# A change to a kernel

A Trainium2 kernel in raw Bass. Each change is traced through the code before it is run; then its result is given, and at the end why.

## The inputs

From the reference program:

~~~python
D_MODEL = 2048
BATCH = 1
SEQ = 512
DEPTH = 1
N_MIXERS = 3
D_INNER = D_MODEL
DIFF_HEADS = 8
DIFF_QK_DIM = D_INNER // (2 * DIFF_HEADS)
DIFF_V_DIM = 2 * DIFF_QK_DIM
MOBA_HEADS = 16
MOBA_HEAD_DIM = D_INNER // MOBA_HEADS
MOBA_BLOCK = 256
MOBA_TOPK = 3
MOBA_Q_CHUNK = 32
FOX_HEADS = 16
FOX_HEAD_DIM = D_INNER // FOX_HEADS
FORGET_W_SCALE = 0.1
FORGET_B_MIN = 2.0
FORGET_B_MAX = 5.0
REL_BUCKETS = 32
REL_MAX_DIST = 128
REL_HEADS = 16
Q_BLOCK = 128
LN_EPS = 1e-5
RMS_EPS = 1e-5
NEG = -1e30
DN_ALPHA = (2.0 * DEPTH) ** 0.25
DN_BETA = (8.0 * DEPTH) ** -0.25
kernel_name = "hybrid_diff_moba_fox_deepnorm"
~~~

The reference program's inputs, by name, type and shape:

~~~text
x: float32 [1, 512, 2048]
rel_bias: float32 [32, 16]
w_in_0: float32 [2048, 8192]
lam_q1_0: float32 [128]
lam_k1_0: float32 [128]
lam_q2_0: float32 [128]
lam_k2_0: float32 [128]
subln_g_0: float32 [256]
w_out_0: float32 [2048, 2048]
ln_g_0: float32 [2048]
ln_b_0: float32 [2048]
w_in_1: float32 [2048, 8192]
w_out_1: float32 [2048, 2048]
ln_g_1: float32 [2048]
ln_b_1: float32 [2048]
w_in_2: float32 [2048, 8208]
b_f_2: float32 [16]
w_out_2: float32 [2048, 2048]
ln_g_2: float32 [2048]
ln_b_2: float32 [2048]
w_in_3: float32 [2048, 8192]
lam_q1_3: float32 [128]
lam_k1_3: float32 [128]
lam_q2_3: float32 [128]
lam_k2_3: float32 [128]
subln_g_3: float32 [256]
w_out_3: float32 [2048, 2048]
ln_g_3: float32 [2048]
ln_b_3: float32 [2048]
~~~

## The kernel

This version passes the check below. Parts that the changes do not touch are left out, as marked.

~~~python
from contextlib import ExitStack
import math
import concourse.bass as bass
import numpy as np
from concourse import mybir
ALU = mybir.AluOpType
ACT = mybir.ActivationFunctionType
F32 = mybir.dt.float32
F32R = mybir.dt.float32r
P = 128
SEQ = 512
D = 2048
PAIRS = 8
PW = D // PAIRS
HD = PW // 2
ST = SEQ // P
XK = 2
KT = D // P
# ... lines 19 to 24 stand in the diff
RING = 4
LEAD = RING - 1
NC = 512
CHUNKS = D // NC
OK = QE // NC
# ... lines 30 to 33 left out
SCALE = float(HD) ** -0.5
LAM_INIT = 0.8 - 0.6 * math.exp(-0.3 * 0)
ALPHA = 2.0 ** 0.25
EPS = 1e-5
MASKED = -1e30
LOWEST = -3.0e38
def diff_layer(nc, x, rel_bias, lam_q1, lam_k1, lam_q2, lam_k2, subln_g, ln_g, ln_b, x_cols, w_in_tiles,
               w_out_tiles, out):
    with ExitStack() as ctx:
        def sb(name, shape, dt=F32):
            return ctx.enter_context(nc.sbuf_tensor(name, shape, dt))
        def sem(name):
            return ctx.enter_context(nc.semaphore(name))
        xg_split = sb("xg_split", [P, 2, KT, SEQ], F32R)
# ... lines 48 to 54 left out
        qT = operands[:, 0:2 * QE].rearrange("p (l h s) -> p l h s", l=2, h=2)
        kT = operands[:, 2 * QE:4 * QE].rearrange("p (l h s) -> p l h s", l=2, h=2)
        v = operands[:, 4 * QE:6 * QE].rearrange("p (l t e) -> p l t e", l=2, t=ST)
        aT = operands[:, 6 * QE:8 * QE].rearrange("p (b l s) -> p b l s", b=2, l=2)
        w_late = operands[:].rearrange("p (q l e) -> p q l e", q=4, l=2)
        g_early = operands[:, 0:4 * QE].rearrange("p (l k s) -> p l k s", l=2, k=EARLY)
        scratch = sb("scratch", [P, 2 * D])
        logits = scratch[:, 0:1024].rearrange("p (h s) -> p h s", h=2)
# ... lines 63 to 75 stand in the diff
        lam_exp = sb("lam_exp", [P, 2])
        lam_diff = sb("lam_diff", [P, 1])
        neg_lam = sb("neg_lam", [P, 1])
        sub_raw = sb("sub_raw", [P, 2])
        sub_g = sb("sub_g", [P, 2])
# ... lines 81 to 84 left out
        inv_sum = sb("inv_sum", [P, ST, 2])
# ... lines 86 to 89 left out
        o_scale = sb("o_scale", [P, ST])
        stats = sb("stats", [P, ST, CHUNKS, 6])
        mean_var = sb("mean_var", [P, ST, 2])
        var_eps = sb("var_eps", [P, ST])
        r_std = sb("r_std", [P, ST])
        shift = sb("shift", [P, ST])
        line_dram = nc.dram_tensor("bias_lines", (16, BIAS_W), F32, kind="Internal")
        bias_dram = nc.dram_tensor("bias_by_distance", (16, P, BIAS_W), F32, kind="Internal")
        proj = ctx.enter_context(nc.psum_tensor("proj", [P, 4, 512], F32))
        att = ctx.enter_context(nc.psum_tensor("att", [P, 4, 512], F32))
# ... lines 100 to 105 stand in the diff
        sub_loaded = sem("sub_loaded")
        table_loaded = sem("table_loaded")
# ... lines 108 to 111 left out
        ln_loaded = sem("ln_loaded")
# ... lines 113 to 123 left out
        xT_hi = sem("xT_hi")
        xT_ready = sem("xT_ready")
# ... lines 126 to 134 stand in the diff
        scores_done = sem("scores_done")
        tile_begun = sem("tile_begun")
# ... lines 137 to 142 left out
        aT_done = sem("aT_done")
        aT_hi = sem("aT_hi")
        aT_ready = sem("aT_ready")
        av_done = sem("av_done")
        sq_ready = sem("sq_ready")
# ... lines 148 to 154 stand in the diff
        g_split = sem("g_split")
        tile_done = sem("tile_done")
        r_ready = sem("r_ready")
        stats_ready = sem("stats_ready")
        mv_ready = sem("mv_ready")
        var_ready = sem("var_ready")
        r_std_ready = sem("r_std_ready")
        shift_ready = sem("shift_ready")
        act_normed = sem("act_normed")
# ... lines 164 to 177 stand in the diff
            return w_split[:, c, part, FIRST[i].start * PW:FIRST[i].stop * PW]
        def first_raw(i, c):
            return w_raw[:, c, FIRST[i].start * PW:FIRST[i].stop * PW]
        def split_view(n_static, part):
            return w_split[:, ring(n_static), part]
# ... lines 183 to 195 left out
        def _(sp):
            def load_x(i):
                tiles = X_UNITS[i]
                sp.dma_start(x_raw[:, tiles], x_cols[:, tiles]).then_inc(x_loaded[i], 16)
            def load_first(i, c, done):
                rows = w_in_tiles[c * QK * P:c * QK * P + P, FIRST[i].start * PW:FIRST[i].stop * PW]
                sp.dma_start(first_raw(i, c), rows).then_inc(done, 16)
# ... lines 203 to 210 stand in the diff
                n = TOTAL + c * OQ + i
                tile = c * OQ + i
                sp.wait_ge(w_ready, n - RING + 1)
                sp.dma_start(w_raw[:, ring(n)], w_out_tiles[tile * P:(tile + 1) * P, :]
# ... lines 215 to 236 left out
            with sp.Fori(1, PAIRS) as p:
                for j in range(QUARTERS):
                    load_in(p, j)
            for c in range(CHUNKS):
# ... lines 241 to 247 stand in the diff
                for cols in VECTOR_PIECES:
                    sp.wait_ge(rows_ready, len(VECTOR_PIECES) * s + VECTOR_PIECES.index(cols) + 1)
                    sp.dma_start(out[0, s * P:(s + 1) * P, cols], r_rows[:, s, cols]).then_inc(out_stored, 16)
                sp.wait_ge(pool_rows_ready, s + 1)
# ... lines 252 to 255 left out
        def _(pool):
# ... lines 257 to 276 left out
            for p in range(PAIRS):
# ... lines 278 to 284 left out
                for t in range(ST):
                    n = ST * p + t + 1
                    pool.wait_ge(sq_ready, n)
                    nc.gpsimd.tensor_scalar(mean_sq[:, t:t + 1], sq_sum[:, t:t + 1], 1.0 / PW, EPS,
                                            ALU.mult, ALU.add).then_inc(mean_ready, 1)
                    pool.wait_ge(mean_ready, n)
# ... lines 291 to 299 stand in the diff
                part = r_rows[:, s, POOL_PIECE]
                pool.wait_ge(act_normed, s + 1)
                nc.gpsimd.tensor_tensor(part, part, ln_g_all[:, POOL_PIECE], ALU.mult).then_inc(pool_scaled, 1)
                pool.wait_ge(pool_scaled, s + 1)
                nc.gpsimd.tensor_tensor(part, part, ln_b_all[:, POOL_PIECE], ALU.add).then_inc(pool_rows_ready, 1)
        @block.scalar
        def _(act):
            def split_hi_at(p, j):
                a = j + LEAD
                act.wait_ge(raw_loaded[ring(a)], p * (16 * QUARTERS // RING) + 16 * (a // RING + 1))
                if not (isinstance(p, int) and p == 0 and j == 0):
                    act.wait_ge(quarter_done, p * QUARTERS + j)
                nc.scalar.activation(split_view(a, 0), w_raw[:, ring(a)], ACT.Copy).then_inc(w_hi, 1)
# ... lines 313 to 334 stand in the diff
                    e = logits[:, h, 0:(t + 1) * P]
                    nc.scalar.activation(e, e, ACT.Exp, bias=neg_max[:, h:h + 1],
                                         accum_out=row_sum[:, h:h + 1]).then_inc(exp_ready, 1)
# ... lines 338 to 371 stand in the diff
            for i in range(2):
                xT_split(i)
                for c in range(2):
                    act.wait_ge(first_loaded[2 * i + c], 16)
                    nc.scalar.activation(first_view(i, c, 0), first_raw(i, c), ACT.Copy).then_inc(first_hi, 1)
            xT_split(2)
            for c in range(2):
                act.wait_ge(raw_loaded[c], 16)
                nc.scalar.activation(first_view(2, c, 0), first_raw(2, c), ACT.Copy).then_inc(w_hi, 1)
            xT_split(3)
# ... lines 382 to 388 stand in the diff
                if j == 4:
# ... lines 390 to 413 stand in the diff
                    if c == 0 and i in G_STEPS:
                        g_split_hi(G_STEPS[i])
                    for n in out_splits(c, i):
                        act.wait_ge(raw_loaded[ring(n)], 16 * (n // RING + 1))
                        if n < LAST:
                            act.wait_ge(quarter_done, n - LEAD)
# ... lines 420 to 424 left out
                    if i == OQ - 2:
                        if c == 0:
                            for n in G_REST:
                                g_split_hi(n)
                            act.wait_ge(silu_ready, PAIRS * ST)
# ... lines 430 to 436 stand in the diff
                                     bias=shift[:, s:s + 1]).then_inc(act_normed, 1)
        @block.vector
        def _(dve):
            def split_lo_at(p, j):
                a = j + LEAD
                dve.wait_ge(w_hi, p * QUARTERS + a + 1)
                nc.vector.tensor_tensor(split_view(a, 1), w_raw[:, ring(a)],
                                        split_view(a, 0).bitcast(F32), ALU.subtract).then_inc(w_ready, 1)
            def xT_split(i):
                dve.wait_ge(xT_hi, i + 1)
# ... lines 447 to 474 stand in the diff
                    dve.wait_ge(a_ready, p * ST + t)
                if t == 0:
                    dve.wait_ge(bias_loaded, p * 16 + 16)
                dve.sem_inc(tile_begun, 1)
                for h in range(2):
                    nc.vector.tensor_tensor_reduce(
                        out=logits[:, h, 0:(t + 1) * P], in0=scores[:, h, 0:(t + 1) * P],
                        in1=bias[:, h, (ST - 1 - t) * P:SEQ], scale=1.0, scalar=LOWEST,
                        op0=ALU.add, op1=ALU.max, accum_out=row_max[:, h:h + 1]).then_inc(max_ready, 1)
                dve.wait_ge(max_ready, (p * ST + t + 1) * 2)
# ... lines 485 to 492 stand in the diff
                nc.vector.scalar_tensor_tensor(mix[:], row_sum[:, 0:1], neg_lam[:], inv_sum[:, t, 1:2],
                                               ALU.mult, ALU.mult).then_inc(mix_ready, 1)
                if not (isinstance(p, int) and p == 0 and t < 2):
                    dve.wait_ge(aT_done, n - 2)
                dve.wait_ge(mix_ready, n)
                cols = slice(0, (t + 1) * P)
# ... lines 499 to 542 stand in the diff
                                        ALU.subtract).then_inc(w_ready, 1)
# ... lines 544 to 557 left out
            for j in range(QUARTERS):
# ... lines 559 to 562 left out
                if j == 2:
# ... lines 564 to 569 left out
                    nc.vector.tensor_scalar(sub_g[:], sub_raw[:], 1.0 - LAM_INIT, None, ALU.mult).then_inc(sub_ready, 1)
                if j == 4:
                    dve.wait_ge(lam_exped, 1)
                    nc.vector.tensor_tensor(lam_diff[:], lam_exp[:, 1:2], lam_exp[:, 0:1],
                                            ALU.subtract).then_inc(lam_step, 1)
                    dve.wait_ge(lam_step, 1)
# ... lines 576 to 589 stand in the diff
                nc.vector.tensor_tensor(xg_split[:, 1, tiles], g[:, tiles], xg_split[:, 0, tiles].bitcast(F32),
                                        ALU.subtract).then_inc(g_split, 1)
            def out_banks(c):
                return proj if c % 2 == 0 else att
# ... lines 594 to 599 left out
            for c in range(CHUNKS):
                for i in range(OQ):
# ... lines 602 to 613 left out
                    elif i < ST:
                        if i == 0:
                            dve.wait_ge(quarter_done, TOTAL + OQ * c)
                            if c == 1:
                                dve.wait_ge(g_split, len(G_ORDER) + EARLY // 2)
                        residual(c - 1, i)
            for s in range(ST):
                c = CHUNKS - 1
                dve.wait_ge(tile_done, s + 1)
                residual(c, s)
# ... lines 624 to 643 stand in the diff
                return nc.tensor.matmul(dst, lhsT, rhs, start=start, stop=stop, skip_group_check=True)
            def first_quarters():
                for kk in range(QK):
                    x_hi, x_lo = xg_split[:, 0, kk], xg_split[:, 1, kk]
                    if kk < 3:
                        pe.wait_ge(xT_ready, kk + 1)
                    for c in range(2):
# ... lines 651 to 655 left out
                        for e in range(2):
                            cols = slice(e * P, (e + 1) * P)
                            dst = proj[:, 2 * c + e]
                            mm(dst, w[0][:, kk, cols], x_hi, kk == 0, False)
                            mm(dst, w[0][:, kk, cols], x_lo, False, False)
                            last = mm(dst, w[1][:, kk, cols], x_hi, False, False)
                        if kk == QK - 1:
                            last.then_inc(quarter_done, 1)
            def quarter(p, j):
# ... lines 665 to 704 stand in the diff
                    mm(dst, qT[:, 0, h, rows], kT[:, 0, h, 0:n], True, False)
                    mm(dst, qT[:, 0, h, rows], kT[:, 1, h, 0:n], False, False)
                    last = mm(dst, qT[:, 1, h, rows], kT[:, 0, h, 0:n], False, True)
                last.then_inc(scores_done, 1)
            def turn_a(p, t):
# ... lines 710 to 728 stand in the diff
                    a_hi, a_lo = aT[:, t % 2, 0, cols], aT[:, t % 2, 1, cols]
                    mm(dst, a_hi, v[:, 0, kt], kt == 0, False)
# ... lines 731 to 769 stand in the diff
                dst = (proj if c % 2 == 0 else att)[:, s]
                for kk in range(OK):
                    k = i * OK + kk
                    rows = slice(s * P, (s + 1) * P)
                    src = g_early if c == 0 and k < EARLY else xg_split
# ... lines 775 to 779 left out
                    last = mm(dst, g_lo_part, wh, False, final and kk == OK - 1)
                return last
            for c in range(CHUNKS - 1):
                for i in range(OQ):
                    n = TOTAL + c * OQ + i
                    pe.wait_ge(w_ready, n + 1)
                    if c == 0:
                        pe.wait_ge(g_split, i + 1)
                    elif i == 0 and c == 1:
                        pe.wait_ge(g_split, len(G_ORDER) + EARLY // 2)
# ... lines 790 to 797 stand in the diff
                        late_inserts(PAIRS - 1, i)
            pe.wait_ge(r_ready, 2 * ST)
            for s in range(ST):
                for i in range(OQ):
                    n = LAST + i
                    if s == 0:
                        pe.wait_ge(w_ready, n + 1)
                    last = out_product(CHUNKS - 1, i, s, out_split_view(n, 0), out_split_view(n, 1),
                                       i == 0, i == OQ - 1)
                last.then_inc(tile_done, 1)
LAST = PAIRS * QUARTERS + (CHUNKS - 1) * OQ
# ... lines 809 to 815 stand in the diff
    n = np.maximum(dist, 1).astype(np.float32)
# ... lines 817 to 824 left out
def kernel(**inputs):
# ... lines 826 to 831 left out
    for name in _INS:
        a = _np.ascontiguousarray(inputs[name])
        arrays[f"in_{name}_dram"] = a
        args.append(nc.dram_tensor(f"in_{name}_dram", a.shape, _mybir.dt.from_np(a.dtype), kind="ExternalInput").ap())
# ... lines 836 to 842 stand in the diff
        arrays[f"{name}_dram"] = a
        args.append(nc.dram_tensor(f"{name}_dram", a.shape, _mybir.dt.from_np(a.dtype), kind="ExternalInput").ap())
    args.append(nc.dram_tensor("out_dram", (1, SEQ, D), _mybir.dt.float32, kind="ExternalOutput").ap())
# ... lines 846 to 848 left out
~~~

## The check

Each version is built for the chip and then run in the instruction-level simulator with its race detector on. The run must end, and the outputs must be finite and agree with the reference within bounds. A version can fail by a data race, a semaphore race, a deadlock, NaN or inf, wrong values, a read of memory that it has not written, or a refusal by the build. The simulator fills memory that was never written with NaN and refuses most reads of bytes that still belong to an earlier tile. The race detector takes semaphore waits and drains, with what follows from them, as order. Queue order serves between TensorE's matmuls and transposes, except in the row-tile case below; on another engine it does not order a compute instruction's write after an earlier compute instruction's read, whatever the distance. It also counts as data races, when nothing orders them, two engines on one PSUM bank and 32-partition quadrant, reads included; two matmuls from different row tiles of one tiling mode into one bank and quadrant; and two Pool instructions in which different Q7 cores both read or both write the same 16 partitions, the cores being counted from each operand's start partition. A wait on an engine's compute instruction covers its earlier compute instructions. Most reads of SBUF or PSUM bytes last written under another tensor's name are refused, padding included.

## Change 1, to the kernel above

~~~diff
--- before.py
+++ after.py
@@ -19,6 +19,8 @@
 X_UNITS = [slice(0, 1), slice(1, 2), *(slice(k, k + XK) for k in range(2, KT, XK))]
 QK = 4
 QUARTERS = 4 * 4
+VZ = 2 * 4
+VK = KT // (QUARTERS - VZ)
 QE = QK * PW
 FIRST = [slice(0, 1), slice(1, 2), slice(2, QK)]
 EARLY = 4
@@ -63,13 +65,13 @@
         a_rows = scratch[:, 1024:2048].rearrange("p (b s) -> p b s", b=2)
         lam_vecs = scratch[:, 2048:2048 + 4 * HD].rearrange("p (i n) -> p i n", i=4)
         lam_prod = scratch[:, 2560:2560 + 2 * HD].rearrange("p (i n) -> p i n", i=2)
-        silu_z = scratch[:, 2048:3072].rearrange("p (e s) -> p e s", e=2)
-        normed = scratch[:, 3072:4096].rearrange("p (t e) -> p t e", t=ST)
+        silu_z = scratch[:, 2048:3072].rearrange("p (t e) -> p t e", t=ST)
+        gated = scratch[:, 3072:4096].rearrange("p (t e) -> p t e", t=ST)
         bias_line = scratch[0:16, 1024:1024 + BIAS_W]
         ln_g_all, ln_b_all = scratch[:, 0:D], scratch[:, D:2 * D]
         bias = sb("bias", [P, 2, SEQ])
         x_res = sb("x_res", [P, ST, NC])
-        z_gain = x_res[:, 0:2]
+        z_rows = x_res[:, 0:2].rearrange("p a (b e) -> p (a b) e", e=PW)
         ident = sb("ident", [P, P])
         table = sb("table", [16, BUCKETS])
         lam_sum = sb("lam_sum", [P, 2])
@@ -100,6 +102,9 @@
         scores = att[:, 0:2]
         turned = att[:, 2]
         av = att[:, 3, 0:PW]
+        g_banks, b_banks = proj, att
+        def bank_cols(banks, cols):
+            return banks[:, cols.start // NC:cols.stop // NC].rearrange("p b n -> p (b n)")
         x_loaded = [sem(f"x_loaded{i}") for i in range(len(X_UNITS))]
         raw_loaded = [sem(f"raw_loaded{i}") for i in range(RING)]
         small_loaded = sem("small_loaded")
@@ -126,9 +131,13 @@
         w_hi = sem("w_hi")
         w_ready = sem("w_ready")
         quarter_done = sem("quarter_done")
-        chunk_hi = sem("chunk_hi")
-        chunk_moved = sem("chunk_moved")
-        z_moved = sem("z_moved")
+        q_hi = sem("q_hi")
+        q_moved = sem("q_moved")
+        k_hi = sem("k_hi")
+        k_moved = sem("k_moved")
+        vz_done = sem("vz_done")
+        vz_hi = sem("vz_hi")
+        vz_moved = sem("vz_moved")
         z_denom = sem("z_denom")
         z_inv = sem("z_inv")
         silu_ready = sem("silu_ready")
@@ -148,7 +157,7 @@
         mean_ready = sem("mean_ready")
         rms_ready = sem("rms_ready")
         o_scale_ready = sem("o_scale_ready")
-        normed_ready = sem("normed_ready")
+        gated_ready = sem("gated_ready")
         nT_done = sem("nT_done")
         g_ready = sem("g_ready")
         g_hi = sem("g_hi")
@@ -164,14 +173,17 @@
         pool_scaled = sem("pool_scaled")
         pool_rows_ready = sem("pool_rows_ready")
         centred = sem("centred")
+        ln_moved = sem("ln_moved")
         rows_ready = sem("rows_ready")
         TOTAL = PAIRS * QUARTERS
         def ring(n):
             return n % RING
         def chunk_part(p, j):
-            if isinstance(p, int) and p == 0 and j < 8:
+            if isinstance(p, int) and p == 0:
                 return j % 2, j // 2
-            return j // 4, j % 4
+            return j // QK, j % QK
+        def turned_a(t):
+            return turned[:, P:3 * P] if t == 1 else turned[:, 0:(t + 1) * P]
         def x_unit_of(k):
             return next(i for i, tiles in enumerate(X_UNITS) if tiles.start <= k < tiles.stop)
         def first_view(i, c, part):
@@ -203,8 +215,11 @@
             def load_in(p, j):
                 if not (isinstance(p, int) and p == 0 and j < RING):
                     sp.wait_ge(w_ready, p * QUARTERS + (j - RING + 1))
-                kind, part = chunk_part(p, j)
-                tile = p * QUARTERS + kind * QK + part
+                if j < VZ:
+                    c, part = chunk_part(p, j)
+                    tile = p * QUARTERS + c * QK + part
+                else:
+                    tile = p * QUARTERS + j
                 sp.dma_start(w_raw[:, ring(j)], w_in_tiles[bass.ds(tile * P, P), :]
                              ).then_inc(raw_loaded[ring(j)], 16)
             def load_out(c, i):
@@ -241,7 +256,7 @@
                 for i in range(OQ):
                     load_out(c, i)
                 if c == 1:
-                    sp.wait_ge(g_ready, PAIRS * ST)
+                    sp.wait_ge(g_ready, PAIRS * 2)
                     sp.dma_start(ln_g_all, ln_g.unsqueeze(0).to_broadcast([P, D])).then_inc(ln_loaded, 16)
                     sp.dma_start(ln_b_all, ln_b.unsqueeze(0).to_broadcast([P, D])).then_inc(ln_loaded, 16)
             for s in range(ST):
@@ -291,9 +306,6 @@
                     nc.gpsimd.tensor_tensor(rms[:, t:t + 1], mean_sq[:, t:t + 1], minus_half[:],
                                             ALU.pow).then_inc(rms_ready, 1)
             for s in range(ST):
-                pool.wait_ge(mv_ready, s + 1)
-                nc.gpsimd.tensor_scalar(var_eps[:, s:s + 1], mean_var[:, s, 1:2], 1.0, EPS,
-                                        ALU.mult, ALU.add).then_inc(var_ready, 1)
                 pool.wait_ge(var_ready, s + 1)
                 nc.gpsimd.tensor_tensor(r_std[:, s:s + 1], var_eps[:, s:s + 1], minus_half[:],
                                         ALU.pow).then_inc(r_std_ready, 1)
@@ -313,22 +325,22 @@
             def xT_split(i):
                 act.wait_ge(x_loaded[i], 16)
                 nc.scalar.activation(xg_split[:, 0, X_UNITS[i]], x_raw[:, X_UNITS[i]], ACT.Copy).then_inc(xT_hi, 1)
-            def chunk(p, c):
-                act.wait_ge(quarter_done, 7 if isinstance(p, int) and p == 0 and c == 0
-                            else p * QUARTERS + 4 * (c + 1))
-                src = proj[:, 2 * (c % 2):2 * (c % 2) + 2]
-                if c == 0:
-                    nc.scalar.activation(qT[:, 0], src, ACT.Copy, scale=SCALE).then_inc(chunk_hi, 1)
-                elif c == 1:
-                    nc.scalar.activation(kT[:, 0], src, ACT.Copy).then_inc(chunk_hi, 1)
-                elif c == 2:
-                    nc.scalar.activation(v[:, 0], src.rearrange("p b (t e) -> p (b t) e", t=2),
-                                         ACT.Copy).then_inc(chunk_hi, 1)
-                else:
-                    nc.scalar.activation(silu_z, src, ACT.Exp, scale=-1.0)
-                    for e in range(2):
-                        last = nc.scalar.activation(z_gain[:, e], src[:, e], ACT.Copy, scale=sub_g[:, e:e + 1])
-                    last.then_inc(z_moved, 1)
+            def q_chunk(p):
+                act.wait_ge(quarter_done, 7 if isinstance(p, int) and p == 0 else p * QUARTERS + QK)
+                nc.scalar.activation(qT[:, 0], proj[:, 0:2], ACT.Copy, scale=SCALE).then_inc(q_hi, 1)
+            def k_chunk(p):
+                act.wait_ge(quarter_done, p * QUARTERS + VZ)
+                for e in range(2):
+                    nc.scalar.activation(kT[:, 0, e], proj[:, 2 + e], ACT.Copy).then_inc(k_hi, 1)
+            def vz_tiles(p):
+                for s in range(ST):
+                    if s < ST - 1:
+                        act.wait_ge(vz_done, p * (ST - 1) + s + 1)
+                    else:
+                        act.wait_ge(quarter_done, (p + 1) * QUARTERS)
+                    nc.scalar.activation(silu_z[:, s], proj[:, s, PW:2 * PW], ACT.Exp, scale=-1.0)
+                    nc.scalar.activation(z_rows[:, s], proj[:, s, PW:2 * PW], ACT.Copy)
+                    nc.scalar.activation(v[:, 0, s], proj[:, s, 0:PW], ACT.Copy).then_inc(vz_hi, 1)
             def exps(p, t):
                 act.wait_ge(neg_max_ready, p * ST + t + 1)
                 for h in range(2):
@@ -338,34 +350,46 @@
             def aT_split(p, t):
                 if not (isinstance(p, int) and p == 0 and t < 2):
                     act.wait_ge(av_done, p * ST + t - 1)
-                act.wait_ge(aT_done, p * ST + t + 1)
-                nc.scalar.activation(aT[:, t % 2, 0, 0:(t + 1) * P], turned[:, 0:(t + 1) * P],
-                                     ACT.Copy).then_inc(aT_hi, 1)
+                act.wait_ge(aT_done, p * ST + max(t, 1) + 1)
+                nc.scalar.activation(aT[:, t % 2, 0, 0:(t + 1) * P], turned_a(t), ACT.Copy).then_inc(aT_hi, 1)
             def norm(p, t):
-                if t == 0 and not (isinstance(p, int) and p == 0):
-                    act.wait_ge(g_ready, p * ST)
                 act.wait_ge(av_done, p * ST + t + 1)
-                nc.scalar.activation(normed[:, t], av, ACT.Square, scale=inv_sum[:, t, 0:1],
+                nc.scalar.activation(gated[:, t], av, ACT.Square, scale=inv_sum[:, t, 0:1],
                                      accum_out=sq_sum[:, t:t + 1]).then_inc(sq_ready, 1)
-                act.wait_ge(o_scale_ready, p * ST + t + 1)
-                nc.scalar.activation(normed[:, t], av, ACT.Copy,
-                                     scale=o_scale[:, t:t + 1]).then_inc(normed_ready, 1)
+            def g_copy(p, i):
+                act.wait_ge(nT_done, 2 * p + i + 1)
+                for e in range(2):
+                    src = turned.rearrange("p (t e s) -> p e t s", t=2, e=2)[:, e]
+                    dst = g[:, bass.ds(p * 2 + e, 1), 2 * i * P:2 * (i + 1) * P]
+                    last = nc.scalar.activation(dst.rearrange("p k (t s) -> p (k t) s", t=2), src, ACT.Copy,
+                                                scale=sub_g[:, e:e + 1])
+                last.then_inc(g_ready, 1)
             def late_steps(p, j):
-                if j == 0:
-                    chunk(p, 3)
-                if j <= 1:
-                    norm(p, j + 2)
-            def own_steps(p, j):
+                if j in (1, 2):
+                    aT_split(p, j + 1)
+                if 1 <= j <= 4:
+                    norm(p, j - 1)
+                if j in (4, 6):
+                    g_copy(p, j // 2 - 2)
+            def slot(p, j, late):
+                if j == VZ:
+                    k_chunk(p)
+                split_hi_at(p, j)
+                if late:
+                    late_steps(p - 1, j)
                 if j == (7 if isinstance(p, int) and p == 0 else 4):
-                    chunk(p, 0)
-                if j in (8, 12):
-                    chunk(p, j // 4 - 1)
+                    q_chunk(p)
+                if j == 13:
+                    aT_split(p, 0)
+                    aT_split(p, 1)
                 if 10 <= j < 14:
                     exps(p, j - 10)
-                if j >= 12:
-                    aT_split(p, j - 12)
-                if j >= 14:
-                    norm(p, j - 14)
+            def g_early_hi():
+                act.wait_ge(g_ready, (PAIRS - 1) * 2)
+                act.wait_ge(scores_done, PAIRS * ST)
+                for i in range(EARLY // 2):
+                    nc.scalar.activation(g_early[:, 0, 2 * i:2 * i + 2], g[:, 2 * i:2 * i + 2],
+                                         ACT.Copy).then_inc(g_hi, 1)
             def first_split(i):
                 act.wait_ge(raw_loaded[i], 16)
                 nc.scalar.activation(split_view(i, 0), w_raw[:, i], ACT.Copy).then_inc(w_hi, 1)
@@ -382,7 +406,7 @@
             xT_split(4)
             first_split(2)
             for j in range(QUARTERS):
-                split_hi_at(0, j)
+                slot(0, j, False)
                 if j in (1, 3):
                     xT_split(j + 4)
                     xT_split(j + 5)
@@ -390,24 +414,23 @@
                     act.wait_ge(lam_sums, 2)
                     nc.scalar.activation(lam_exp[:], lam_sum[:], ACT.Exp).then_inc(lam_exped, 1)
                     act.wait_ge(sub_ready, 1)
-                own_steps(0, j)
-            with act.Fori(1, PAIRS) as p:
+            vz_tiles(0)
+            with act.Fori(1, PAIRS - 1) as p:
                 for j in range(QUARTERS):
-                    split_hi_at(p, j)
-                    late_steps(p - 1, j)
-                    own_steps(p, j)
+                    slot(p, j, True)
+                vz_tiles(p)
+            for j in range(QUARTERS):
+                slot(PAIRS - 1, j, True)
+                if j == 14:
+                    g_early_hi()
+            vz_tiles(PAIRS - 1)
             def g_split_hi(i):
                 if i == OQ - 1:
-                    act.wait_ge(g_ready, PAIRS * ST)
+                    act.wait_ge(g_ready, PAIRS * 2)
                 else:
-                    act.wait_ge(g_ready, (PAIRS - 1) * ST)
+                    act.wait_ge(g_ready, (PAIRS - 1) * 2)
                 act.wait_ge(quarter_done, TOTAL)
                 nc.scalar.activation(xg_split[:, 0, 2 * i:2 * i + 2], g[:, 2 * i:2 * i + 2],
-                                     ACT.Copy).then_inc(g_hi, 1)
-            act.wait_ge(g_ready, (PAIRS - 1) * ST)
-            act.wait_ge(scores_done, PAIRS * ST)
-            for i in range(EARLY // 2):
-                nc.scalar.activation(g_early[:, 0, 2 * i:2 * i + 2], g[:, 2 * i:2 * i + 2],
                                      ACT.Copy).then_inc(g_hi, 1)
             for c in range(CHUNKS):
                 for i in range(OQ):
@@ -430,7 +453,17 @@
                         else:
                             act.wait_ge(r_ready, ST * c)
                         load_res(act, c)
+            act.wait_ge(ln_loaded, 32)
+            act.wait_ge(r_ready, (CHUNKS - 1) * ST)
+            for c in range(CHUNKS):
+                last = nc.scalar.activation(g_banks[:, c], ln_g_all[:, c * NC:(c + 1) * NC], ACT.Copy)
+            last.then_inc(ln_moved, 1)
             for s in range(ST):
+                if s == ST - 1:
+                    act.wait_ge(r_ready, CHUNKS * ST - 1)
+                    for c in range(CHUNKS - 1):
+                        last = nc.scalar.activation(b_banks[:, c], ln_b_all[:, c * NC:(c + 1) * NC], ACT.Copy)
+                    last.then_inc(ln_moved, 1)
                 act.wait_ge(shift_ready, s + 1)
                 part = r_rows[:, s, POOL_PIECE]
                 nc.scalar.activation(part, part, ACT.Identity, scale=r_std[:, s:s + 1],
@@ -447,28 +480,28 @@
                 tiles = X_UNITS[i]
                 nc.vector.tensor_tensor(xg_split[:, 1, tiles], x_raw[:, tiles], xg_split[:, 0, tiles].bitcast(F32),
                                         ALU.subtract).then_inc(xT_ready, 1)
-            def chunk(p, c):
-                dve.wait_ge(chunk_hi, p * 3 + c + 1)
-                src = proj[:, 2 * (c % 2):2 * (c % 2) + 2]
-                if c == 0:
-                    nc.vector.scalar_tensor_tensor(qT[:, 1], src, SCALE, qT[:, 0].bitcast(F32),
-                                                   ALU.mult, ALU.subtract).then_inc(chunk_moved, 1)
-                elif c == 1:
-                    nc.vector.tensor_tensor(kT[:, 1], src, kT[:, 0].bitcast(F32),
-                                            ALU.subtract).then_inc(chunk_moved, 1)
-                else:
-                    nc.vector.tensor_tensor(v[:, 1], src.rearrange("p b (t e) -> p (b t) e", t=2),
-                                            v[:, 0].bitcast(F32), ALU.subtract).then_inc(chunk_moved, 1)
+            def q_chunk(p):
+                dve.wait_ge(q_hi, p + 1)
+                nc.vector.scalar_tensor_tensor(qT[:, 1], proj[:, 0:2], SCALE, qT[:, 0].bitcast(F32),
+                                               ALU.mult, ALU.subtract).then_inc(q_moved, 1)
+            def k_chunk(p):
+                for e in range(2):
+                    dve.wait_ge(k_hi, 2 * p + e + 1)
+                    nc.vector.tensor_tensor(kT[:, 1, e], proj[:, 2 + e], kT[:, 0, e].bitcast(F32),
+                                            ALU.subtract).then_inc(k_moved, 1)
+            def vz_tiles(p):
+                for s in range(ST):
+                    dve.wait_ge(vz_hi, p * ST + s + 1)
+                    nc.vector.tensor_tensor(v[:, 1, s], proj[:, s, 0:PW], v[:, 0, s].bitcast(F32),
+                                            ALU.subtract).then_inc(vz_moved, 1)
             def silu(p, t):
-                if t == 0:
-                    dve.wait_ge(z_moved, p + 1)
-                    nc.vector.tensor_scalar(silu_z, silu_z, 1.0, None, ALU.add).then_inc(z_denom, 1)
-                    dve.wait_ge(z_denom, p + 1)
-                part = silu_z[:, :, t * P:(t + 1) * P]
+                part = silu_z[:, t]
+                dve.wait_ge(vz_hi, p * ST + t + 1)
+                nc.vector.tensor_scalar(part, part, 1.0, None, ALU.add).then_inc(z_denom, 1)
+                dve.wait_ge(z_denom, p * ST + t + 1)
                 nc.vector.reciprocal(part, part).then_inc(z_inv, 1)
                 dve.wait_ge(z_inv, p * ST + t + 1)
-                nc.vector.tensor_tensor(part, part, z_gain[:, :, t * P:(t + 1) * P],
-                                        ALU.mult).then_inc(silu_ready, 1)
+                nc.vector.tensor_tensor(part, part, z_rows[:, t], ALU.mult).then_inc(silu_ready, 1)
             def logits_of(p, t):
                 dve.wait_ge(scores_done, p * ST + t + 1)
                 if not (isinstance(p, int) and p == 0 and t == 0):
@@ -485,8 +518,6 @@
                 nc.vector.tensor_scalar(neg_max[:], row_max[:], -1.0, None, ALU.mult).then_inc(neg_max_ready, 1)
             def combine(p, t):
                 n = p * ST + t + 1
-                if not (isinstance(p, int) and p == 0):
-                    dve.wait_ge(normed_ready, n - ST)
                 dve.wait_ge(exp_ready, n * 2)
                 nc.vector.reciprocal(inv_sum[:, t], row_sum[:]).then_inc(inv_ready, 1)
                 dve.wait_ge(inv_ready, n)
@@ -499,44 +530,55 @@
                 nc.vector.scalar_tensor_tensor(a_rows[:, t % 2, cols], logits[:, 1, cols], mix[:],
                                                logits[:, 0, cols], ALU.mult, ALU.add).then_inc(a_ready, 1)
             def aT_split(p, t):
-                dve.wait_ge(aT_hi, p * ST + t + 1)
+                dve.wait_ge(aT_hi, p * ST + max(t, 1) + 1)
                 cols = slice(0, (t + 1) * P)
-                nc.vector.tensor_tensor(aT[:, t % 2, 1, cols], turned[:, cols],
+                nc.vector.tensor_tensor(aT[:, t % 2, 1, cols], turned_a(t),
                                         aT[:, t % 2, 0, cols].bitcast(F32), ALU.subtract).then_inc(aT_ready, 1)
-            def norm(p, t):
-                dve.wait_ge(rms_ready, p * ST + t + 1)
+            def gate(p, t):
+                n = p * ST + t + 1
+                dve.wait_ge(rms_ready, n)
                 nc.vector.tensor_tensor(o_scale[:, t:t + 1], rms[:, t:t + 1], inv_sum[:, t, 0:1],
                                         ALU.mult).then_inc(o_scale_ready, 1)
-            def gate(p, t):
-                dve.wait_ge(nT_done, p * ST + t + 1)
-                dve.wait_ge(silu_ready, p * ST + t + 1)
-                turned_n = turned[:, 0:PW].rearrange("p (e s) -> p e s", e=2)
-                rows = slice(t * P, (t + 1) * P)
-                nc.vector.tensor_tensor(g[:, bass.ds(p * 2, 2), rows], turned_n, silu_z[:, :, rows],
-                                        ALU.mult).then_inc(g_ready, 1)
+                dve.wait_ge(o_scale_ready, n)
+                dve.wait_ge(silu_ready, n)
+                nc.vector.scalar_tensor_tensor(gated[:, t], av, o_scale[:, t:t + 1], silu_z[:, t],
+                                               ALU.mult, ALU.mult).then_inc(gated_ready, 1)
             def late_steps(p, j):
-                if j <= 1:
-                    norm(p, j + 2)
-                if j < 4:
-                    silu(p, j)
+                if j == 0:
+                    silu(p, 0)
+                    silu(p, 1)
+                if j in (1, 2):
+                    aT_split(p, j + 1)
                 if 1 <= j <= 4:
                     gate(p, j - 1)
+                if j in (1, 2):
+                    silu(p, j + 1)
             def slot(p, j, late):
-                if 10 <= j < 14:
+                if j == VZ:
+                    k_chunk(p)
+                if 10 <= j < 13:
                     logits_of(p, j - 10)
+                if j == 13:
+                    combine(p, 2)
+                    logits_of(p, 3)
                 split_lo_at(p, j)
                 if late:
                     late_steps(p - 1, j)
-                if 10 <= j < 14:
+                if j in (10, 11):
                     combine(p, j - 10)
                 if j == (7 if isinstance(p, int) and p == 0 else 4):
-                    chunk(p, 0)
-                if j in (8, 12):
-                    chunk(p, j // 4 - 1)
-                if j >= 12:
-                    aT_split(p, j - 12)
-                if j >= 14:
-                    norm(p, j - 14)
+                    q_chunk(p)
+                if j == 13:
+                    aT_split(p, 0)
+                    aT_split(p, 1)
+                if j == 14:
+                    combine(p, 3)
+            def g_early_lo():
+                for i in range(EARLY // 2):
+                    dve.wait_ge(g_hi, i + 1)
+                    nc.vector.tensor_tensor(g_early[:, 1, 2 * i:2 * i + 2], g[:, 2 * i:2 * i + 2],
+                                            g_early[:, 0, 2 * i:2 * i + 2].bitcast(F32),
+                                            ALU.subtract).then_inc(g_split, 1)
             def first_split(i):
                 dve.wait_ge(w_hi, i + 1)
                 nc.vector.tensor_tensor(split_view(i, 1), w_raw[:, i], split_view(i, 0).bitcast(F32),
@@ -576,14 +618,16 @@
                     nc.vector.tensor_scalar(neg_lam[:], lam_diff[:], LAM_INIT, None,
                                             ALU.subtract).then_inc(lam_step, 1)
                     dve.wait_ge(lam_step, 2)
-            with dve.Fori(1, PAIRS) as p:
+            vz_tiles(0)
+            with dve.Fori(1, PAIRS - 1) as p:
                 for j in range(QUARTERS):
                     slot(p, j, True)
-            for i in range(EARLY // 2):
-                dve.wait_ge(g_hi, i + 1)
-                nc.vector.tensor_tensor(g_early[:, 1, 2 * i:2 * i + 2], g[:, 2 * i:2 * i + 2],
-                                        g_early[:, 0, 2 * i:2 * i + 2].bitcast(F32),
-                                        ALU.subtract).then_inc(g_split, 1)
+                vz_tiles(p)
+            for j in range(QUARTERS):
+                slot(PAIRS - 1, j, True)
+                if j == 14:
+                    g_early_lo()
+            vz_tiles(PAIRS - 1)
             def g_split_lo(i):
                 dve.wait_ge(g_hi, EARLY // 2 + G_ORDER.index(i) + 1)
                 tiles = slice(2 * i, 2 * i + 2)
@@ -624,20 +668,27 @@
                 dve.wait_ge(stats_ready, ST * c + s + 1)
                 nc.vector.bn_aggr(mean_var[:, s], stats[:, s].rearrange("p c k -> p (c k)")).then_inc(mv_ready, 1)
                 dve.wait_ge(mv_ready, s + 1)
+                nc.vector.tensor_scalar(var_eps[:, s:s + 1], mean_var[:, s, 1:2], EPS, None, ALU.add
+                                        ).then_inc(var_ready, 1)
                 if s == 0:
                     dve.wait_ge(ln_loaded, 32)
-                for cols in VECTOR_PIECES:
+                    dve.wait_ge(ln_moved, 1)
+                if s == ST - 1:
+                    dve.wait_ge(ln_moved, 2)
+                for cols in CENTRE_PIECES:
                     nc.vector.scalar_tensor_tensor(r_rows[:, s, cols], r_rows[:, s, cols], mean_var[:, s, 0:1],
-                                                   ln_g_all[:, cols], ALU.subtract, ALU.mult).then_inc(centred, 1)
-                    if cols == VECTOR_PIECES[0]:
+                                                   bank_cols(g_banks, cols), ALU.subtract, ALU.mult
+                                                   ).then_inc(centred, 1)
+                    if cols == CENTRE_PIECES[0]:
                         dve.wait_ge(r_std_ready, s + 1)
                         nc.vector.scalar_tensor_tensor(shift[:, s:s + 1], mean_var[:, s, 0:1], -1.0,
                                                        r_std[:, s:s + 1], ALU.mult, ALU.mult
                                                        ).then_inc(shift_ready, 1)
                 for i, cols in enumerate(VECTOR_PIECES):
-                    dve.wait_ge(centred, len(VECTOR_PIECES) * s + i + 1)
+                    dve.wait_ge(centred, len(CENTRE_PIECES) * s + min(i, 1) + 1)
                     nc.vector.scalar_tensor_tensor(r_rows[:, s, cols], r_rows[:, s, cols], r_std[:, s:s + 1],
-                                                   ln_b_all[:, cols], ALU.mult, ALU.add).then_inc(rows_ready, 1)
+                                                   bank_cols(b_banks, cols) if s == ST - 1 else ln_b_all[:, cols],
+                                                   ALU.mult, ALU.add).then_inc(rows_ready, 1)
         @block.tensor
         def _(pe):
             def mm(dst, lhsT, rhs, start, stop):
@@ -665,40 +716,50 @@
                 c, part = chunk_part(p, j)
                 opening = isinstance(p, int) and p == 0
                 pe.wait_ge(w_ready, p * QUARTERS + j + 1)
-                if part == 0 and c == 1:
-                    if not opening:
-                        pe.wait_ge(z_moved, p)
-                elif part == 0 and not (isinstance(p, int) and p == 0 and c == 0):
-                    pe.wait_ge(chunk_moved, p * 3 + (c // 2) + (c // 3))
+                if part == 0 and not opening:
+                    pe.wait_ge(vz_moved, p * ST - 2 + 2 * c)
                 w = [split_view(j, l).rearrange("p (k n) -> p k n", k=QK) for l in range(2)]
-                bank = 2 * (c % 2)
                 for kk in range(QK):
                     k = part * QK + kk
                     x_hi, x_lo = xg_split[:, 0, k], xg_split[:, 1, k]
                     first, final = k == 0, k == KT - 1
                     if opening and c == 0 and k == X_UNITS[x_unit_of(k)].start:
                         pe.wait_ge(xT_ready, x_unit_of(k) + 1)
-                    if c == 2:
-                        for s in range(ST):
-                            rows = slice(s * P, (s + 1) * P)
-                            dst = proj[:, bank + s // 2, (s % 2) * PW:(s % 2 + 1) * PW]
-                            mm(dst, x_hi[:, rows], w[0][:, kk], first and s % 2 == 0, False)
-                            mm(dst, x_hi[:, rows], w[1][:, kk], False, False)
-                            last = mm(dst, x_lo[:, rows], w[0][:, kk], False, final and s % 2 == 1)
-                    else:
-                        for e in range(2):
-                            cols = slice(e * P, (e + 1) * P)
-                            dst = proj[:, bank + e]
-                            mm(dst, w[0][:, kk, cols], x_hi, first, False)
-                            mm(dst, w[0][:, kk, cols], x_lo, False, False)
-                            last = mm(dst, w[1][:, kk, cols], x_hi, False, final)
+                    for e in range(2):
+                        cols = slice(e * P, (e + 1) * P)
+                        dst = proj[:, 2 * c + e]
+                        mm(dst, w[0][:, kk, cols], x_hi, first, False)
+                        mm(dst, w[0][:, kk, cols], x_lo, False, False)
+                        last = mm(dst, w[1][:, kk, cols], x_hi, False, final)
                 last.then_inc(quarter_done, 1)
+            def vz_part(p, j):
+                part = j - VZ
+                pe.wait_ge(w_ready, p * QUARTERS + j + 1)
+                w = [split_view(j, l).rearrange("p (k n) -> p k n", k=VK) for l in range(2)]
+                for s in range(ST):
+                    if part == 0:
+                        if s == 0:
+                            pe.wait_ge(q_moved, p + 1)
+                        elif s >= 2:
+                            pe.wait_ge(k_moved, 2 * p + s - 1)
+                    rows = slice(s * P, (s + 1) * P)
+                    dst = proj[:, s]
+                    for kk in range(VK):
+                        k = part * VK + kk
+                        x_hi, x_lo = xg_split[:, 0, k, rows], xg_split[:, 1, k, rows]
+                        mm(dst, x_hi, w[0][:, kk], k == 0, False)
+                        mm(dst, x_hi, w[1][:, kk], False, False)
+                        last = mm(dst, x_lo, w[0][:, kk], False, k == KT - 1)
+                    if s == ST - 1:
+                        last.then_inc(quarter_done, 1)
+                    elif j == QUARTERS - 1:
+                        last.then_inc(vz_done, 1)
             def scores_of(p, t):
                 if t == 0:
-                    pe.wait_ge(chunk_moved, p * 3 + 2)
+                    pe.wait_ge(k_moved, 2 * p + 2)
                 if t:
                     pe.wait_ge(max_ready, p * (2 * ST) + 2 * t)
-                n = max(t + 1, 2) * P
+                n = (t + 1) * P
                 rows = slice(t * P, (t + 1) * P)
                 for h in range(2):
                     dst = scores[:, h, 0:n]
@@ -710,19 +771,19 @@
                 pe.wait_ge(a_ready, p * ST + t + 1)
                 if t == 0:
                     if not (isinstance(p, int) and p == 0):
-                        pe.wait_ge(g_ready, p * ST)
-                else:
+                        pe.wait_ge(g_ready, 2 * p)
+                elif t > 1:
                     pe.wait_ge(aT_ready, p * ST + t)
                 for kt in range(t + 1):
-                    cols = slice(kt * P, (kt + 1) * P)
-                    last = nc.tensor.transpose(turned[:, cols], a_rows[:, t % 2, cols], ident[:])
+                    src = slice(kt * P, (kt + 1) * P)
+                    dst = slice((kt + (t == 1)) * P, (kt + (t == 1) + 1) * P)
+                    last = nc.tensor.transpose(turned[:, dst], a_rows[:, t % 2, src], ident[:])
                 last.then_inc(aT_done, 1)
             def weigh_v(p, t):
                 pe.wait_ge(aT_ready, p * ST + t + 1)
-                if t == 0:
-                    pe.wait_ge(chunk_moved, p * 3 + 3)
+                pe.wait_ge(vz_moved, p * ST + t + 1)
                 if not (isinstance(p, int) and p == 0 and t == 0):
-                    pe.wait_ge(normed_ready, p * ST + t)
+                    pe.wait_ge(gated_ready, p * ST + t)
                 dst = av
                 for kt in range(t + 1):
                     cols = slice(kt * P, (kt + 1) * P)
@@ -731,39 +792,46 @@
                     mm(dst, a_hi, v[:, 1, kt], False, False)
                     last = mm(dst, a_lo, v[:, 0, kt], False, kt == t)
                 last.then_inc(av_done, 1)
-            def turn_normed(p, t):
-                pe.wait_ge(normed_ready, p * ST + t + 1)
-                if t == 0:
+            def turn_gated(p, i):
+                pe.wait_ge(gated_ready, p * ST + 2 * i + 2)
+                if i == 0:
                     pe.wait_ge(aT_ready, p * ST + ST)
                 else:
-                    pe.wait_ge(g_ready, p * ST + t)
-                for e in range(2):
-                    last = nc.tensor.transpose(turned[:, e * P:(e + 1) * P],
-                                               normed[:, t, e * P:(e + 1) * P], ident[:])
+                    pe.wait_ge(g_ready, 2 * p + 1)
+                for t in range(2):
+                    for e in range(2):
+                        last = nc.tensor.transpose(turned[:, (2 * t + e) * P:(2 * t + e + 1) * P],
+                                                   gated[:, 2 * i + t, e * P:(e + 1) * P], ident[:])
                 last.then_inc(nT_done, 1)
             def late_inserts(p, j):
-                if j == 0:
-                    weigh_v(p, 3)
-                if j < 4:
-                    turn_normed(p, j)
+                if j < ST:
+                    weigh_v(p, j)
+                if j < 2:
+                    turn_a(p, j + 2)
+                if j in (3, 5):
+                    turn_gated(p, j // 2 - 1)
             def own_inserts(p, j):
                 if 9 <= j < 13:
                     scores_of(p, j - 9)
-                if 11 <= j < 15:
-                    turn_a(p, j - 11)
-                if 13 <= j:
-                    weigh_v(p, j - 13)
+                if j == 12:
+                    turn_a(p, 0)
+                    turn_a(p, 1)
             pe.wait_ge(consts_ready, 1)
             for i in range(WARM):
                 nc.tensor.matmul(att[:, 3, 0:P], ident[:], ident[:], start=True, stop=True)
             first_quarters()
             for j in range(QUARTERS):
-                if j > 1:
+                if j >= VZ:
+                    vz_part(0, j)
+                elif j > 1:
                     quarter(0, j)
                 own_inserts(0, j)
             with pe.Fori(1, PAIRS) as p:
                 for j in range(QUARTERS):
-                    quarter(p, j)
+                    if j < VZ:
+                        quarter(p, j)
+                    else:
+                        vz_part(p, j)
                     late_inserts(p - 1, j)
                     own_inserts(p, j)
             def out_product(c, i, s, w_hi_part, w_lo_part, first, final):
@@ -790,8 +858,8 @@
                     elif i == 0:
                         pe.wait_ge(r_ready, ST)
                     for s in range(ST):
-                        if c == 0 and i == 0 and s == 2:
-                            pe.wait_ge(z_moved, PAIRS)
+                        if c == 0 and i == 0:
+                            pe.wait_ge(vz_moved, (PAIRS - 1) * ST + s + 1)
                         last = out_product(c, i, s, split_view(n, 0), split_view(n, 1), i == 0, i == OQ - 1)
                     last.then_inc(quarter_done, 1)
                     if c == 0:
@@ -809,7 +877,8 @@
 G_STEPS = {i: i + 2 for i in range(OQ - 3)}
 G_REST = [OQ - 1, 0, 1]
 G_ORDER = [*G_STEPS.values(), *G_REST]
-VECTOR_PIECES = [slice(0, D // 2), slice(D // 2, 3 * D // 4)]
+CENTRE_PIECES = [slice(0, NC), slice(NC, 3 * NC)]
+VECTOR_PIECES = [slice(c * NC, (c + 1) * NC) for c in range(CHUNKS - 1)]
 POOL_PIECE = slice(3 * D // 4, D)
 def _bucket_runs():
     dist = SEQ - 1 - np.arange(SEQ)
@@ -836,7 +905,10 @@
     cols = _np.ascontiguousarray(inputs["x"][0].reshape(SEQ, KT, P).transpose(2, 1, 0))
     arrays["x_cols_dram"] = cols
     args.append(nc.dram_tensor("x_cols_dram", cols.shape, _mybir.dt.from_np(cols.dtype), kind="ExternalInput").ap())
-    w_in = inputs["w_in_0"].reshape(4, QK, P, 4, PAIRS, PW).transpose(4, 3, 0, 2, 1, 5)
+    w = inputs["w_in_0"].reshape(KT, P, 4, PAIRS, PW)
+    qk = w[:, :, :2].reshape(4, QK, P, 2, PAIRS, PW).transpose(4, 3, 0, 2, 1, 5).reshape(PAIRS, VZ, P, QE)
+    vz = w[:, :, 2:].reshape(KT // VK, VK, P, 2, PAIRS, PW).transpose(4, 0, 2, 1, 3, 5).reshape(PAIRS, VZ, P, QE)
+    w_in = _np.concatenate([qk, vz], axis=1)
     w_out = inputs["w_out_0"].reshape(OQ, OK, P, CHUNKS, NC).transpose(3, 0, 2, 1, 4)
     for name, tiles in (("w_in_tiles", w_in), ("w_out_tiles", w_out)):
         a = _np.ascontiguousarray(tiles).reshape(-1, QE)
~~~

### Trace

1. The hunks in order.
- Constants: `VZ = 8`, `VK = 16 // 8 = 2`.
- `silu_z` becomes per row tile; `normed` becomes `gated`; `z_gain` becomes `z_rows` in `x_res[:, 0:2]`.
- `g_banks = proj`, `b_banks = att`, `bank_cols`.
- New semaphores `q_hi`, `q_moved`, `k_hi`, `k_moved`, `vz_done`, `vz_hi`, `vz_moved`, `gated_ready`, `ln_moved`.
- `chunk_part`; `turned_a` puts t=1 at `turned[:, P:3P]`.
- SP: tile index for j ≥ 8; `g_ready` target 16.
- Pool: the `var_eps` instruction and its `mv_ready` wait go.
- ACT: `q_chunk`, `k_chunk`, `vz_tiles`, `g_copy`, new slot order, pair 7 peeled, LN copies into PSUM.
- DVE: matching splits, `gate` reads `av`, `combine` loses its `normed_ready` wait, `var_eps`, centring from PSUM.
- PE: `vz_part` over `proj` banks 0–3, `turn_gated`, `weigh_v` moved into the late steps, scores width `(t+1)*P`.
- Pieces and host weight layout.

2. `proj` hand-over. `quarter` part 0 waits `vz_moved >= 4p-2` (c=0, banks 0,1) and `4p` (c=1, banks 2,3); for p=1 these are 2 and 4, tiles s=0,1 and s=0..3 of pair 0. DVE's subtract follows `vz_hi`, raised by ACT's third read of that bank, which covers the two before it. `vz_part` waits `q_moved >= p+1` for banks 0,1, `k_moved >= 2p+1` for bank 2, `2p+2` for bank 3. ACT `vz_tiles` waits `vz_done` 3p+1..3p+3, then `quarter_done >= 16(p+1)`. In `k_chunk` DVE reads bank 2 while ACT reads bank 3: separate banks, closed.

3. Does `k == 0` clear another group? Each `s` owns a whole bank, 512 columns (`QE / VK = 512`), one group. The host `vz` layout gives (kk, v|z, PW), so v is columns 0:256 and z 256:512, matching the reads.

4. `turned` (att bank 2). `turn_a(p,0)` and `(p,1)` write columns 0:128 and 128:384. ACT `aT_split(p,0)` waits `aT_done >= 4p+2`, past both. DVE `aT_split(p,0)` waits `aT_hi >= 4p+2`, past both ACT reads. `turn_a(p,2)` waits `aT_ready >= 4p+2`, `turn_a(p,3)` `4p+3`; `turn_gated` waits `aT_ready 4p+4` or `g_ready 2p+1`; `turn_a(p+1,0)` waits `g_ready 2p+2`. The bank has one user at a time.

5. `aT` slot t%2: ACT waits `av_done >= 4p+t-1`. For (p,2): 4p+1, `weigh_v(p,0)`, issued at PE slot 0 before `turn_a(p,2)`. DVE's low half follows `aT_hi`. Closed.

6. `v`, `silu_z`, `z_rows` rewritten by `vz_tiles(p+1)`. ACT has waited `av_done >= 4p+4` in `norm(p,3)`, so the `v` readers are done; DVE's write follows `vz_hi`. ACT `g_copy(p,1)` waits `nT_done >= 2p+2`, and `turn_gated(p,1)` waited `gated_ready >= 4p+4`, the last DVE read of `silu_z`, behind `silu_ready`. Pair 0's `silu_z` overlays `lam_vecs`; ACT's `lam_sums` wait at j=4 precedes it.

7. Removed `g_ready` wait in `norm`. Can Square overwrite `gated[:, t]` under a transpose of the previous pair? `g_copy(p-1,·)` waited `nT_done >= 2p` on ACT a whole pair earlier: no. DVE's write follows Square through `sq_ready`, Pool, `rms_ready`. The same chain keeps ACT and DVE apart on `av`; `weigh_v` waits `gated_ready >= 4p+t`.

8. Removed `normed_ready` wait in `combine`. `inv_sum[:, t]` of pair p+1 is written from slot 10. Readers from pair p: `combine`'s own read for `mix` (DVE waited `mix_ready`), and in slots 1–4 Square (DVE waited `rms_ready`) and `gate`'s multiply (DVE waited `o_scale_ready`). `o_scale` and `sq_sum` rewrites lie behind `weigh_v`'s `gated_ready` wait and the `w_hi` waits.

9. Cycles, slots 8–14. ACT `k_chunk` before `split_hi_at(8)` needs `quarter_done 16p+8`, which needs `w_ready 16p+8`, from slot 4. PE `vz_part(12)` needs the slot-9 split. `scores_of(3)` needs `max_ready` of t=2, DVE slot 12. DVE slot 13: `combine(2)` waits `aT_done >= 4p+1` and ACT `exps(2)` (slot 12); `logits_of(3)`; `split_lo(13)` needs ACT `split_hi(13)`, needing `quarter_done 16p+13`. `turn_a(0,1)` need `combine(0,1)` and, after pair 0, `g_ready >= 2p`, from ACT slot 6. ACT `aT_split(0,1)` then `exps(3)`; DVE's `logits_of(3)` is ahead of its own `aT_split`. `combine(3)` waits `aT_done 4p+2`. No loop closes.

10. Cycles, late slots. PE slot 0 `weigh_v(0)`, `turn_a(2)`; ACT slot 1 `aT_split(2)`, `norm(0)`; DVE slot 1 `aT_split(2)`, `gate(0)`; PE slot 1 `weigh_v(1)` needs `gate(0)`. PE slot 3 `turn_gated(0)` needs `gate(1)` and `aT_ready` 4 (slot 2). ACT slot 4 `norm(3)`, `g_copy(0)`, `q_chunk`. PE slot 5 needs `gate(3)`; ACT `g_copy(1)` at slot 6, behind `split_hi(6)`, which needs quarter 5, issued before `turn_gated(1)`. For pair 7 in the output phase the calls of `late_steps` are left out; the printed G steps i=0..4 need only `g_ready 14`, and `G_REST` at i=6 needs 16, which `g_copy(7,1)` at step 6 gives if called first.

11. `g_early` (operands 0:4QE, the qT and kT bytes). ACT waits `scores_done >= 32`, from PE slot 12 of pair 7, and `g_ready >= 14`, its own slot 6. `v` sits at 4QE:6QE and is untouched. Peeled `split_hi_at(7, 15)` has a=18, n=130, an output weight SP loads after `w_ready 127`, as the loop did.

12. LN gain into `proj`. ACT waits `r_ready >= 12`, covering the residual reads of chunk 2 in `proj`; chunk 3 accumulates in `att`. `ln_loaded` follows `g_ready 16`, past every scratch use. DVE waits `ln_moved >= 1` before reading banks 0 and 1:3. ACT is done with `proj` then.

13. LN bias into `att` banks 0–2. ACT waits `r_ready >= 15`, residuals s=0..2 of chunk 3, each behind `tile_done`. PE meanwhile writes bank 3 and DVE reads bank 3: other banks. DVE waits `ln_moved >= 2` at s=3. ACT's s=0..2 steps need `shift_ready`, given in DVE iteration s; `r_ready 15` comes in iteration 2; no cycle. Both `ln_moved` increments are ACT's, in order. Writes are fp32, and each DVE instruction has one PSUM tensor input, as the Trainium skill (PSUM — Partial Sum Buffer) requires.

14. `centred` counts: pieces i=0,1,2 wait 2s+1, 2s+2, 2s+2; columns 0:512 then 512:1536 match. `rows_ready` gives three per s, and SP uses `len(VECTOR_PIECES)`; the final `out_stored` wait is left out. Pool keeps `var_ready`, now raised by DVE after `mv_ready`.

15. Values. `g = sub_g · transpose(av·o_scale·z/(1+e^-z))`; `g_copy` reads `turned` as (t e s), the order `turn_gated` writes, with `sub_g[:, e]` per partition. The score width n=128 for t=0 equals what `logits_of` reads. The Trainium skill does not say whether a 128-column float32r matmul is restricted. ACT's `Fori` now holds a register-offset write to `g`, as a three-dimensional pattern within the partition.

16. `x_res` reload over `z_rows`: `act.wait_ge(silu_ready, PAIRS * ST)` still covers the last reader, `silu(7,3)`.

17. Weighing. No printed access is left unordered, no wait cycle was found, counts agree. The riskiest new access is the ACT copy of `ln_b_all` into `att` banks 0–2 while chunk 3 finishes, closed by `act.wait_ge(r_ready, CHUNKS * ST - 1)` and `dve.wait_ge(ln_moved, 2)`. Residual risk lies in the omitted output-phase lines. The forecast is a pass.

Verdict before the run: it passes the check (chance of passing: 72 in 100).

### Result

The version passed the check. It also gave the right result on a Trainium2 chip.

## Why change 1 passed

A near version failed with a data race:

~~~text
PsumBankConflict: PSUM bank conflict (core 0): Activation READ(att) and the earlier PE WRITE(att) both use PSUM bank 6, partitions 0-31, and nothing orders them: the earlier instruction is PE instruction #347 and engine Activation is only synchronized with PE instructions through #345.
Prior Instruction I-2391 :  PE Matmult out=[dt.float32@att_set+1280:[[2048, 128], [1, 128]]] in=[dt.float32@ident_set:[[128, 128], [1, 128]], dt.float32@scratch_set+1664:[[4096, 128], [1, 128]]] start_tensor_calc=True stop_tensor_calc=True is_transpose=True tile_size=(128, 128) tile_position=(0, 0)  update:S[aT_done]++1
[cut]
~~~

From that version to this one:

~~~diff
--- before.py
+++ after.py
@@ -351,5 +351,5 @@
                 if not (isinstance(p, int) and p == 0 and t < 2):
                     act.wait_ge(av_done, p * ST + t - 1)
-                act.wait_ge(aT_done, p * ST + t + 1)
+                act.wait_ge(aT_done, p * ST + max(t, 1) + 1)
                 nc.scalar.activation(aT[:, t % 2, 0, 0:(t + 1) * P], turned_a(t), ACT.Copy).then_inc(aT_hi, 1)
             def norm(p, t):
@@ -531,5 +531,5 @@
                                                logits[:, 0, cols], ALU.mult, ALU.add).then_inc(a_ready, 1)
             def aT_split(p, t):
-                dve.wait_ge(aT_hi, p * ST + t + 1)
+                dve.wait_ge(aT_hi, p * ST + max(t, 1) + 1)
                 cols = slice(0, (t + 1) * P)
                 nc.vector.tensor_tensor(aT[:, t % 2, 1, cols], turned_a(t),
~~~

`turned` (`att[:, 2]`, bank 6 in the message) is the tightest place. The change issues `turn_a(p, 0)` and `turn_a(p, 1)` back to back at `j == 12`. It also narrows PE's `aT_ready` wait from `else` to `elif t > 1`; before the change that wait held the t=1 transposes until both reads of t=0 were done.

The two tiles use disjoint columns, 0:128 and 128:384, but the same bank. The rule comes from the Trainium skill (PSUM — Partial Sum Buffer) and the message agrees: two engines on one bank and quadrant collide whatever the columns, reads included.

The message names the PE side. I-2391 writes `att_set+1280` = 2·512 + 256, which is `turned[:, 256:384]`. It reads `scratch_set+1664` = 1024 + 512 + 128, slot 1 of `a_rows`, `kt = 1`. It is the last transpose of `turn_a(p, 1)`, #347. ACT was synchronized through #345, the single transpose of `turn_a(p, 0)`, so the read is likely `aT_split(p, 0)`, waiting only for `aT_done >= 4p+1`.

`act.wait_ge(aT_done, p * ST + max(t, 1) + 1)` raises that to 4p+2, past #347. The matching `dve.wait_ge(aT_hi, p * ST + max(t, 1) + 1)` keeps DVE's t=0 read off the bank until ACT's t=1 read is done; a version lacking only that line is not run.

The trace in hindsight. Step 4 decided it: it counted `aT_done >= 4p+2` and `aT_hi >= 4p+2` for t=0, the two waits the near version lacked. Step 17 ranked the `ln_b_all` copy as riskiest, whereas the evidence points at `turned`.

Some steps rested on left-out lines: step 10 on the output-phase `late_steps` calls for pair 7, steps 12 and 13 on the `r_ready` increments in `residual`, and step 14 on the final `out_stored` wait. The pass settles these for the check. The doubt in step 15 about a 128-column float32r matmul is settled for this kernel by the build and the right result on the chip.

To carry over. When a change removes a wait so that two TensorE writes share one PSUM bank at different columns, check that each reader waits for the last write into that bank, not only for its own columns. Check also that the ScalarE and VectorE reads of the bank are ordered against each other.
